# A change to a kernel

A Trainium2 kernel in Tile. Each change is traced through the code before it is run; then its result is given, and at the end why.

## The inputs

From the reference program:

~~~python
D_MODEL = 2048
BATCH = 1
SEQ = 256
DEPTH = 1
DEC_BATCH = 8
DEC_SEQ = 8
PAST_LEN = 256
PAGE_SIZE = 128
N_MEM = 256
FOX_HEADS = 8
FOX_HEAD_DIM = 128
FOX_WIDTH = FOX_HEADS * FOX_HEAD_DIM
Q_BLOCK = 128
SSD_HEADS = 16
SSD_HEAD_DIM = 64
SSD_WIDTH = SSD_HEADS * SSD_HEAD_DIM
SSD_GROUPS = 2
SSD_HEADS_PER_GROUP = SSD_HEADS // SSD_GROUPS
SSD_STATE = 128
SSD_CHUNK = 128
CONV_WIDTH = 4
CONV_DIM = SSD_WIDTH + 2 * SSD_GROUPS * SSD_STATE
MIX_WIDTH = FOX_WIDTH + SSD_WIDTH
XATTN_HEADS = 4
XATTN_HEAD_DIM = 128
XATTN_WIDTH = XATTN_HEADS * XATTN_HEAD_DIM
D_FF = 5632
FFN_RESIDUAL = 0.5
EPS = 1e-6
IN_SPLITS = (FOX_WIDTH, 2 * FOX_WIDTH, 3 * FOX_WIDTH, 3 * FOX_WIDTH + FOX_HEADS,
             3 * FOX_WIDTH + FOX_HEADS + SSD_WIDTH,
             3 * FOX_WIDTH + FOX_HEADS + SSD_WIDTH + CONV_DIM)
IN_PROJ_WIDTH = IN_SPLITS[-1] + SSD_HEADS
kernel_name = "fox_ssd_parallel_heads_macaron_decode_step"
~~~

The reference program's inputs, by name, type and shape:

~~~text
x_prompt: float32 [1, 256, 2048]
x_sample: float32 [8, 8, 2048]
cache_fox_k: float32 [1, 20, 128, 8, 128]
cache_fox_v: float32 [1, 20, 128, 8, 128]
cache_fox_logf: float32 [1, 20, 128, 8]
cache_mem_k: float32 [1, 8, 256, 4, 128]
cache_mem_v: float32 [1, 8, 256, 4, 128]
state_ssm: float32 [1, 8, 16, 64, 128]
state_conv: float32 [1, 8, 3, 1536]
page_table: int32 [8, 2]
mem_prompt: float32 [1, 256, 2048]
ffn1_norm: float32 [1, 2048]
ffn1_w_gate: float32 [1, 2048, 5632]
ffn1_w_up: float32 [1, 2048, 5632]
ffn1_w_down: float32 [1, 5632, 2048]
mix_norm: float32 [1, 2048]
w_in: float32 [1, 2048, 5656]
fox_b_f: float32 [1, 8]
fox_q_norm: float32 [1, 128]
fox_k_norm: float32 [1, 128]
conv_w: float32 [1, 4, 1536]
conv_b: float32 [1, 1536]
ssd_dt_bias: float32 [1, 16]
ssd_A_log: float32 [1, 16]
ssd_D: float32 [1, 16]
ssd_out_norm: float32 [1, 1024]
w_out: float32 [1, 2048, 2048]
xattn_norm: float32 [1, 2048]
mem_norm: float32 [1, 2048]
xattn_w_q: float32 [1, 2048, 512]
xattn_w_kv: float32 [1, 2048, 1024]
xattn_q_norm: float32 [1, 128]
xattn_k_norm: float32 [1, 128]
xattn_w_o: float32 [1, 512, 2048]
ffn2_norm: float32 [1, 2048]
ffn2_w_gate: float32 [1, 2048, 5632]
ffn2_w_up: float32 [1, 2048, 5632]
ffn2_w_down: float32 [1, 5632, 2048]
~~~

## The kernel

This version passes the check below. Parts that the changes do not touch are left out, as marked.

~~~python
from contextlib import ExitStack
import numpy as np
import concourse.bass as bass
from concourse import mybir
F32 = mybir.dt.float32
F32R = mybir.dt.float32r
I32 = mybir.dt.int32
AF = mybir.ActivationFunctionType
ALU = mybir.AluOpType
AX = mybir.AxisListType
PSUM = bass.MemoryType.PSUM
P = 128
D = 2048
KD = D // P
TP = 256
TS = 64
T = TP + TS
DFF = 5632
NF = DFF // P
FC = 4
NCH = NF // FC
H = 8
B = 8
XH = 4
NH = 16
NMEM = 256
EPS = 1e-6
NEG = -1e30
SCALE = 128.0 ** -0.5
V_G1, V_GM, V_GX, V_GE, V_G2 = 0, 16, 32, 48, 64
V_FQ, V_FK, V_XQ, V_XK = 80, 81, 82, 83
V_CW, V_CB, V_D, V_GO = 84, 132, 144, 152
V_BIAS, V_AL = 160, 161
NV = 162
C_ID, C_ONE, C_ID2, C_EPS, C_SGN, C_LOW, C_S2 = 0, 128, 256, 320, 321, 322, 323
NC0 = 351
C_MSK, C_MT, C_ES, C_M8, C_TM, C_BM, C_BB = 0, 256, 576, 1088, 1096, 1104, 1112
NC1 = 1144
def constants():
    i = np.arange(P)
    c0 = np.zeros((P, NC0), np.float32)
    c0[:, C_ID:C_ID + P] = np.eye(P)
    c0[:, C_ONE:C_ONE + P] = 1.0
    c0[:, C_ID2:C_ID2 + 64] = np.concatenate([np.eye(64), np.eye(64)])
    c0[:, C_LOW] = np.where(i % 32 >= 16, -1.0, 0.0)
    c0[:, C_EPS] = EPS
    for h in range(H):
# ... lines 48 to 50 left out
    for j in range(4):
        c0[[32 * j, 32 * j + 16], C_S2 + 24 + j] = 1.0
    c0[:, C_SGN] = np.where(i < 32, -1.0, 1.0)
    c1 = np.zeros((P, NC1), np.float32)
    upper = np.where(i[None, :] > i[:, None], NEG, 0.0)
    c1[:, C_MSK + P:C_MSK + 256] = upper
    c1[:, C_MT:C_MT + P] = upper.T
    c1[:, C_MT + P:C_MT + 2 * P] = upper.T
    j = np.arange(TS)
    same = (j[:, None] // 8 == j[None, :] // 8) & (j[:, None] <= j[None, :])
    c1[:TS, C_MT + TP:C_MT + T] = np.where(same, 0.0, NEG)
    for u in range(4):
        for r in range(P):
            b, h = 4 * (u % 2) + r // 32, 4 * (u // 2) + (r // 8) % 4
            c1[b * 8 + h, C_ES + u * P + r] = -1.0
            c1[r, C_BB + u * 8 + b] = 1.0
    sc = np.ones(T)
    sc[[0]] = 0.0
    c2 = np.zeros((48, T), np.float32)
    c2[:8] = sc
    sc = np.ones(T)
    sc[[0, 128] + list(range(256, T, 8))] = 0.0
    c2[8:] = sc
    t = i % 8
    c1[:, C_M8:C_M8 + 8] = np.where(np.arange(8)[None, :] > t[:, None], NEG, 0.0)
    c1[:, C_TM:C_TM + 8] = np.where(np.arange(8)[None, :] == t[:, None], -1.0, 0.0)
    c1[:, C_BM:C_BM + 8] = np.where(np.arange(8)[None, :] == (i % 64 // 8)[:, None], 1.0, 0.0)
    return c0, c1, c2
class Layer:
    def __init__(self, ctx, tc, I, O):
        self.tc, self.nc, self.I, self.O = tc, tc.nc, I, O
        self.ctx = ctx
        self.slot, self.due, self.queue, self.at, self.regs = 0, {}, [], 0, {}
    def pool(self, name, bufs=1, side=None):
        return self.tc.tile_pool(name=name, bufs=bufs, side=side, reuse_waits="tile")
    def step(self, g):
        w = next(g, 0)
        if w:
            self.due.setdefault(self.slot + w, []).append(g)
    def spawn(self, g, after=1):
        self.due.setdefault(self.slot + after, []).append(g)
    def tick(self):
        self.slot += 1
        for g in self.due.pop(self.slot, []):
            self.step(g)
        if self.queue and self.slot >= self.at:
            gap, g = self.queue.pop(0)
            self.at = self.slot + gap
            self.step(g)
    def drain(self):
        while self.due or self.queue:
            self.tick()
    def load(self, dram):
        w = self.g.tile([P, 1024], F32, tag="wr", name="wr", bufs=WR_BUFS)
        self.nc.sync.dma_start(out=w, in_=dram)
        return w
    def unit(self, dram, parts=1):
        g = self.g
        with self.tc.high_priority(offset=AHEAD):
            w = self.load(dram)
            h = g.tile([P, 1024], F32R, tag="wh", name="wh", bufs=WH_BUFS)
            l = g.tile([P, 1024], F32R, tag="wl", name="wl", bufs=WH_BUFS)
            n = 1024 // parts
            for i in range(parts):
                c = slice(i * n, (i + 1) * n)
                self.split(h[:, c], l[:, c], w[:, c])
        return h, l
    def mm3(self, out, wh, wl, xh, xl, first, last):
        mm = self.nc.tensor.matmul
        mm(out=out, lhsT=wh, rhs=xh, start=first, stop=False)
        mm(out=out, lhsT=wh, rhs=xl, start=False, stop=False)
        mm(out=out, lhsT=wl, rhs=xh, start=False, stop=last)
    def first(self, ws, xh, xl, prepare):
        nc, g = self.nc, self.g
        ps = self.small(name="first")
        for i, w in enumerate(ws):
            h = g.tile([P, 1024], F32R, tag="wh", name="wh", bufs=WH_BUFS)
            l = g.tile([P, 1024], F32R, tag="wl", name="wl", bufs=WH_BUFS)
            for u in range(8):
                k, c = 8 * i + u, slice(u * P, (u + 2) * P)
                prepare(k)
                if u % 2 == 0:
# ... lines 133 to 136 left out
    def dense(self, units, xh, xl, ks, n=T, parts=1, ps=None):
        if ps is None:
            ps = self.ps.tile([P, 512], F32, tag="mm", name="mm", bufs=2)
# ... lines 140 to 151 left out
    def narrow(self, dram, xh, xl):
        nc, g = self.nc, self.g
        ps = self.ps.tile([P, 512], F32, tag="mm", name="mm", bufs=2)
        w = self.load(dram)
        for i in range(2):
            t = g.tile([P, 8, 2, 64], F32R, tag=("wh", "wl")[i], name="wn", bufs=WH_BUFS)
# ... lines 158 to 165 left out
    def small(self, cols=512, name="sm"):
        return self.ps.tile([P, cols], F32, tag="sm", name=name, bufs=4)
    def long(self, name):
        return self.ps.tile([P, 512], F32, tag="acc", name=name, bufs=2)
    def split(self, h, l, x, gain=None):
        nc = self.nc
        if gain is None:
            nc.scalar.copy(out=h, in_=x)
            nc.vector.tensor_tensor(out=l, in0=x, in1=h.bitcast(F32), op=ALU.subtract)
        else:
            nc.scalar.activation(out=h, in_=x, func=AF.Identity, scale=gain)
            nc.vector.scalar_tensor_tensor(out=l, in0=x, scalar=gain, in1=h.bitcast(F32), op0=ALU.mult,
                                           op1=ALU.subtract)
    def square_into(self, acc, x, first, n=T, eng=None, pool=None, bufs=2):
        nc = self.nc
        if first:
            nc.scalar.activation(out=acc, in_=x, func=AF.Square)
        else:
            s = (pool or self.g).tile([P, T], F32, tag="sq", name="sq", bufs=bufs)
            nc.scalar.activation(out=s[:, :n], in_=x, func=AF.Square)
            (eng or nc.gpsimd).tensor_tensor(out=acc, in0=acc, in1=s[:, :n], op=ALU.add)
    def rstd(self, acc, count, tag="r", n=T, pool=None, after=1):
        r = (pool or self.g).tile([P, T], F32, tag=tag, name=tag, bufs=1)
        self.spawn(self.rstd_steps(r, acc, count, n), after)
        return r
    def rstd_steps(self, r, acc, count, n):
        nc = self.nc
        ps = self.small(name="ssq")
        accs = acc if isinstance(acc, list) else [acc]
        for i, a in enumerate(accs):
            nc.tensor.matmul(out=ps[:, :n], lhsT=self.ones, rhs=a, start=i == 0, stop=i == len(accs) - 1)
        nc.scalar.activation(out=r[:, :n], in_=ps[:, :n], func=AF.Sqrt, bias=self.eps, scale=1.0 / count)
        nc.vector.reciprocal(out=r[:, :n], in_=r[:, :n])
        yield 0
    def new_x(self, pool=None):
        g = self.g
        self.xh = (pool or g).tile([P, KD, T], F32R, tag="xa", name="xh")
        self.xl = g.tile([P, KD, T], F32R, tag="xb", name="xl")
        self.acc = g.tile([P, T], F32, tag="acc", name="acc", bufs=2)
    def feed(self, m, x, gain):
        self.split(self.xh[:, m, :], self.xl[:, m, :], x, self.vec[:, gain + m:gain + m + 1])
        self.square_into(self.acc, x, m == 0)
    def ffn(self, x, wgu, wd, finish, pg0=None):
        nc = self.nc
        r = self.rstd(self.acc, D, after=1 if pg0 is None else 2)
        xh, xl = self.xh, self.xl
        with self.pool("ffn", 2) as fp:
# ... lines 213 to 227 left out
            for c in range(NCH):
                hh = fp.tile([P, FC, T], F32R, tag="hh", name="hh")
                hl = fp.tile([P, FC, T], F32R, tag="hl", name="hl")
                for j in range(FC):
                    m = c * FC + j
                    def up(parts=1):
                        return self.dense([wgu[1][m, 0], wgu[1][m, 1]], xh, xl, range(KD), T, parts)
                    def gated(pg):
                        a = fp.tile([P, T], F32, tag="a", name="a")
                        nc.vector.tensor_tensor(out=a, in0=pg[:, :T], in1=r, op=ALU.mult)
                        nc.scalar.activation(out=a, in_=a, func=AF.Silu)
                        return a
                    def both(a, pu, j):
                        u = fp.tile([P, T], F32, tag="u", name="u")
                        nc.vector.tensor_tensor(out=u, in0=pu[:, :T], in1=r, op=ALU.mult)
                        nc.vector.tensor_tensor(out=u, in0=u, in1=a, op=ALU.mult)
                        self.split(hh[:, j, :], hl[:, j, :], u)
# ... lines 245 to 256 left out
    def gates_in(self, ps, r):
        u = self.h.tile([P, T], F32, tag="v", name="u", bufs=2)[:48]
        self.nc.scalar.copy(out=u, in_=ps[64:112, :T])
        self.nc.vector.tensor_tensor(out=u, in0=ps[:48, :T], in1=u, op=ALU.add)
        self.nc.vector.tensor_tensor(out=u, in0=u, in1=r[:48], op=ALU.mult)
        return u
    def gates(self, u):
        nc, m = self.nc, self.h
        vec, sgn = self.vec, self.sgn
        R = 48
        tb = m.tile([P, 2], F32, tag="tb", name="tb")
# ... lines 268 to 270 left out
        e = m.tile([P, T], F32, tag="qk", name="e", bufs=4)[:R]
# ... lines 272 to 274 left out
        s = m.tile([P, T], F32, tag="qk", name="s", bufs=4)[:R]
# ... lines 276 to 279 left out
        s2 = m.tile([P, T], F32, tag="qk", name="s2", bufs=4)[:R]
# ... lines 281 to 293 left out
        lg = self.h.tile([P, T], F32, tag="qk", name="lg", bufs=4)
# ... lines 295 to 301 left out
        c2 = self.h.tile([P, T], F32, tag="v", name="c2", bufs=2)
# ... lines 303 to 306 left out
        yield 2
        nc.scalar.copy(out=self.hl[0:48], in_=st[0:48])
        nc.vector.tensor_tensor(out=self.hl[64:112], in0=st[0:48], in1=self.hl[0:48].bitcast(F32), op=ALU.subtract)
        for c in range(2):
            o = c * P
# ... lines 312 to 314 left out
        d = m.tile([P, B, 8], F32, tag="dts", name="dts")
        nc.vector.tensor_tensor(out=d[32:48], in0=av[:, :, 7:8].to_broadcast([16, B, 8]), in1=av, op=ALU.subtract)
        nc.scalar.activation(out=st[96:112, TP:T], in_=d[32:48].rearrange("p b t -> p (b t)"), func=AF.Exp)
        el = m.tile([P, 9], F32, tag="el", name="el")
        nc.scalar.activation(out=el[32:48, 0:1], in_=st[32:48, 255:256], func=AF.Exp)
        nc.scalar.activation(out=el[32:48, 1:9], in_=av[:, :, 7], func=AF.Exp)
        cd = m.tile([P, 9, 16], F32, tag="cdr", name="cdr")
# ... lines 322 to 324 left out
        pt = self.small(name="ptg")
        nt = self.nt
        for k in range(3):
            n = P if k < 2 else TS
            nc.tensor.transpose(pt[:n, k * 112:(k + 1) * 112], st[0:112, k * P:k * P + n], self.ident[0:112, 0:112])
        nc.vector.tensor_copy(out=nt[:, 0:2, :], in_=pt[:, 0:224].rearrange("p (k c) -> p k c", k=2))
        nc.vector.tensor_copy(out=nt[0:TS, 2, :], in_=pt[0:TS, 224:336])
        na = self.na
        nc.vector.tensor_scalar(out=na[:, 0:2, :], in0=nt[:, 0:2, 32:48], scalar1=-1.0, scalar2=None, op0=ALU.mult)
        nc.vector.tensor_scalar(out=na[0:TS, 2, :], in0=nt[0:TS, 2, 32:48], scalar1=-1.0, scalar2=None, op0=ALU.mult)
        for rows in (slice(0, TS), slice(TS, P)):
            nc.scalar.activation(out=self.es[rows], in_=nt[0:TS, 2, 32:48], func=AF.Exp)
        pc = self.small(name="pcd")
        nc.tensor.matmul(out=pc[:, 0:144], lhsT=self.ones[32:48, :], rhs=cd[32:48].rearrange("p b h -> p (b h)"),
                         start=True, stop=True)
        nc.vector.tensor_copy(out=self.cd.rearrange("p b h -> p (b h)"), in_=pc[:, 0:144])
        nc.vector.tensor_tensor_scan(out=self.cp[0:64], data0=self.ones[0:64, 0:1].to_broadcast([64, 264]),
                                     data1=self.lfp[0:64], initial=0.0, op0=ALU.mult, op1=ALU.add)
        yield 2
        pc = self.small(name="pct")
        es = self.c1[0:64, C_ES:C_ES + 512]
        for pr in range(4):
            nc.tensor.matmul(out=pc[:, pr * 8:pr * 8 + 8], lhsT=es[:, pr * P:(pr + 1) * P], rhs=self.cp[0:64, 256:264],
                             start=True, stop=True)
        t = m.tile([P, 4, 8], F32, tag="ctt", name="ctt")
        nc.vector.tensor_tensor(out=t, in0=pc[:, 0:32].rearrange("p (a t) -> p a t", t=8),
                                in1=self.c1[:, C_TM:C_TM + 8].unsqueeze(1).to_broadcast([P, 4, 8]), op=ALU.mult)
        nc.vector.tensor_reduce(out=self.ct, in_=t, axis=AX.X, op=ALU.add)
    def conv(self, j, ps, r):
        nc, s, vec = self.nc, self.s, self.vec
        raw = s.tile([P, 347], F32, tag="raw", name="raw", bufs=2)
# ... lines 356 to 364 left out
        a = s.tile([P, T], F32, tag="cva", name="cva", bufs=2)
# ... lines 366 to 373 left out
            nc.vector.scalar_tensor_tensor(out=as_, in0=sm[:, :, i:i + 8], scalar=w[i], in1=as_, op0=ALU.mult,
                                           op1=ALU.add)
        dst = self.xs[:, j, :] if j < 8 else self.bc[:, j - 8, :]
        nc.scalar.activation(out=dst, in_=a, func=AF.Silu)
    def blocks(self):
        return ((0, P), (P, P), (TP, TS))
    def bc_prep(self):
        nc, s = self.nc, self.s
        self.bn = s.tile([P, 2, 256], F32, tag="bn", name="bn")
        self.bs = s.tile([P, 256], F32, tag="bs", name="bs")
        for k, (o, n) in enumerate(self.blocks()):
            pt = self.small(name="ptb")
            for gr in range(2):
                nc.tensor.transpose(pt[:n, gr * P:(gr + 1) * P], self.bc[:, gr, o:o + n], self.ident)
            if k < 2:
                nc.scalar.copy(out=self.bn[:, k, :], in_=pt[:, 0:256])
            else:
                nc.scalar.copy(out=self.bs[0:TS], in_=pt[0:TS, 0:256])
                nc.scalar.copy(out=self.bs[TS:P], in_=pt[0:TS, 0:256])
        self.cb = s.tile([P, 2, T], F32, tag="cb", name="cb")
        self.cm, self.yo = [], []
        for gr in range(2):
            cm = s.tile([P, B, TS], F32, tag="cm", name="cm", bufs=2)
            nc.gpsimd.memset(cm, 0.0)
            self.cm.append(cm)
            dg = cm.rearrange("p b t -> p (b t)")
            dst = bass.AP(dg.tensor, dg.offset, [list(dg.ap[0]), [TS + 8, B], [1, 8]])
            nc.gpsimd.tensor_copy(out=dst, in_=self.bc[:, 2 + gr, TP:T].rearrange("p (b t) -> p b t", t=8))
        yield 1
        for gr in range(2):
            pt = self.small(name="pcb")
            for o, n in self.blocks():
                nc.tensor.matmul(out=pt[:n, o:o + n], lhsT=self.bc[:, gr, o:o + n], rhs=self.bc[:, 2 + gr, o:o + n],
                                 start=True, stop=True)
            nc.scalar.copy(out=self.cb[:, gr, 0:TP], in_=pt[:, 0:TP])
            nc.scalar.copy(out=self.cb[0:TS, gr, TP:T], in_=pt[0:TS, TP:T])
    def group(self, gr):
        nc, s = self.nc, self.s
        self.xdt = xdt = s.tile([P, 3, 512], F32, tag="xdt", name="xdt")
# ... lines 413 to 420 left out
        xe = []
        for k, n in ((2, TS), (0, P), (1, P)):
            t = s.tile([P, 512], F32, tag="xde", name="xde", bufs=2)
            xe.append(t)
            nc.gpsimd.tensor_tensor(
                out=t[:n].rearrange("p (h q) -> p h q", q=64),
                in0=xdt[:n, k, :].rearrange("p (h q) -> p h q", q=64),
                in1=self.nt[:n, k, 96 + 8 * gr:104 + 8 * gr].unsqueeze(2).to_broadcast([n, 8, 64]), op=ALU.mult)
            if k == 2:
                self.xx = xx = s.tile([P, 512], F32R, tag="xx", name="xx")
                nc.scalar.copy(out=xx[0:TS], in_=t[0:TS])
                nc.vector.tensor_tensor(out=xx[TS:P], in0=t[0:TS], in1=xx[0:TS].bitcast(F32), op=ALU.subtract)
        yield 2
        sl = slice(gr * 512, (gr + 1) * 512)
        self.hs = hs = s.tile([P, 512], F32, tag="hs", name="hs")
        ps = self.small(name="pst")
        nc.tensor.matmul(out=ps, lhsT=self.bn[:, 0, gr * P:(gr + 1) * P], rhs=xe[1], start=True, stop=True)
        nc.scalar.copy(out=hs, in_=ps)
        h1 = s.tile([P, 512], F32, tag="xde", name="h1", bufs=2)
        nc.gpsimd.tensor_tensor(out=h1.rearrange("p (h q) -> p h q", q=64), in0=hs.rearrange("p (h q) -> p h q", q=64),
                                in1=self.cd[:, 0, 8 * gr:8 * gr + 8].unsqueeze(2).to_broadcast([P, 8, 64]),
                                op=ALU.mult)
        yield 1
        ps = self.small(name="pst")
        nc.tensor.matmul(out=ps, lhsT=self.bn[:, 1, gr * P:(gr + 1) * P], rhs=xe[2], start=True, stop=True)
        nc.vector.tensor_tensor(out=h1, in0=h1, in1=ps, op=ALU.add)
        nc.sync.dma_start(out=self.O["p_ssm"][:, sl], in_=h1)
    def sample_read(self, gr, b0):
        nc, s = self.nc, self.s
        bs = (b0, b0 + 1)
        ss = []
        for b in bs:
            ss.append(s.tile([P, 512], F32, tag="ss", name="ss", bufs=5))
            nc.sync.dma_start(out=ss[-1], in_=self.I["sst"][b, gr])
        yield 2
        if b0 == 0:
            self.pyo = self.long("pyo")
        for n, b in enumerate(bs):
            nc.tensor.matmul(out=self.pyo[64 * n:64 * n + 64], lhsT=self.cm[gr][:, b, :], rhs=ss[n], start=b0 == 0,
                             stop=b0 == B - 2)
        gs = slice(gr * P, (gr + 1) * P)
        bb = []
        for n, b in enumerate(bs):
            mask = self.c1[:, C_BM + b:C_BM + b + 1]
            bh = s.tile([P, P], F32R, tag="bh", name="bh", bufs=2)
            bl = s.tile([P, P], F32R, tag="bl", name="bl", bufs=2)
            bb.append((bh, bl))
            nc.vector.tensor_scalar(out=bh, in0=self.bs[:, gs], scalar1=mask, scalar2=None, op0=ALU.mult)
            nc.vector.scalar_tensor_tensor(out=bl[:TS], in0=self.bs[:TS, gs], scalar=mask[:TS],
                                           in1=bh[:TS].bitcast(F32), op0=ALU.mult, op1=ALU.subtract)
            sv = ss[n].rearrange("p (h q) -> p h q", q=64)
            nc.gpsimd.tensor_tensor(
                out=sv, in0=sv, in1=self.cd[:, 1 + b, 8 * gr:8 * gr + 8].unsqueeze(2).to_broadcast([P, 8, 64]),
                op=ALU.mult)
        yield 1
        for n, b in enumerate(bs):
            bh, bl = bb[n]
            ps = self.small(name="pss")
            nc.tensor.matmul(out=ps, lhsT=bh, rhs=self.xx, start=True, stop=False)
            nc.tensor.matmul(out=ps, lhsT=bl[:TS], rhs=self.xx[:TS], start=False, stop=True)
            nc.vector.tensor_tensor(out=ss[n], in0=ss[n], in1=ps, op=ALU.add)
            nc.sync.dma_start(out=self.O["s_ssm"][b, gr], in_=ss[n])
            if n == 0:
                yield 1
        if b0 == B - 2:
            yo = s.tile([P, 512], F32, tag="cm", name="yo", bufs=2)
            self.yo.append(yo)
            nc.vector.tensor_tensor(
                out=yo.rearrange("p (h q) -> p h q", q=64), in0=self.pyo.rearrange("p (h q) -> p h q", q=64),
                in1=self.es[:, 8 * gr:8 * gr + 8].unsqueeze(2).to_broadcast([P, 8, 64]), op=ALU.mult)
    def ssd_heads(self, j):
        nc, s = self.nc, self.s
        gr = j // 4
        e = s.tile([P, P], F32, tag="ebc", name="ebc", bufs=2)
        ws = []
        for hh in range(2):
            h = 2 * j + hh
            pa = self.small(name="pa")
            nc.tensor.matmul(out=pa[:, :T], lhsT=self.sel[:, 8 + h:9 + h].to_broadcast([P, P]), rhs=self.hl,
                             start=True, stop=True)
            w = s.tile([P, T], F32, tag="w", name="w", bufs=4)
            ws.append(w)
            nc.vector.tensor_tensor(out=w, in0=pa[:, :T], in1=self.c1[:, C_MT:C_MT + T], op=ALU.add)
            rows = slice(64 * hh, 64 * hh + 64)
            nc.scalar.activation(out=e[rows], in_=pa[rows, P:TP], func=AF.Exp)
            for k, (o, n) in enumerate(self.blocks()):
                nc.scalar.activation(out=w[:n, o:o + n], in_=w[:n, o:o + n], func=AF.Exp, bias=self.na[:n, k, h:h + 1])
        yield 1
        for w in ws:
            nc.gpsimd.tensor_tensor(out=w[:, 0:TP], in0=w[:, 0:TP], in1=self.cb[:, gr, 0:TP], op=ALU.mult)
            nc.gpsimd.tensor_tensor(out=w[:TS, TP:T], in0=w[:TS, TP:T], in1=self.cb[:TS, gr, TP:T], op=ALU.mult)
        po = self.small(name="po")
        j4 = j % 4
        nc.tensor.matmul(out=po[:, 0:P], lhsT=self.hs[:, j4 * P:(j4 + 1) * P], rhs=self.bc[:, 2 + gr, P:TP], start=True,
                         stop=True)
        nc.vector.tensor_tensor(out=e, in0=po[:, 0:P], in1=e, op=ALU.mult)
        yield 1
        py = self.small(name="py")
        cs = [slice(64 * (2 * j4 + hh), 64 * (2 * j4 + hh) + 64) for hh in range(2)]
        for k, (o, n) in enumerate(self.blocks()):
            for hh, w in enumerate(ws):
                nc.tensor.matmul(out=py[64 * hh:64 * hh + 64, o:o + n], lhsT=self.xdt[:n, k, cs[hh]],
                                 rhs=w[:n, o:o + n], start=True, stop=k < 2)
        for hh in range(2):
            nc.tensor.matmul(out=py[64 * hh:64 * hh + 64, TP:T], lhsT=self.yo[gr][:, cs[hh]],
                             rhs=self.c0[:, C_ID2:C_ID2 + 64], start=False, stop=True)
        y = self.xs[:, j, :]
        nc.vector.scalar_tensor_tensor(out=y, in0=y, scalar=self.vec[:, V_D + j:V_D + j + 1], in1=py[:, :T],
                                       op0=ALU.mult, op1=ALU.add)
        nc.gpsimd.tensor_tensor(out=y[:, P:TP], in0=y[:, P:TP], in1=e, op=ALU.add)
    def gate(self, j, ps, r, between=None):
        nc = self.nc
        z = self.f.tile([P, T], F32, tag="z", name="z", bufs=2)
        nc.vector.tensor_tensor(out=z, in0=ps[:, :T], in1=r, op=ALU.mult)
        if between:
            between()
        nc.scalar.activation(out=z, in_=z, func=AF.Silu)
        y = self.xs[:, j, :]
        nc.vector.tensor_tensor(out=y, in0=y, in1=z, op=ALU.mult)
    def head_norms(self, vs, gains, outs, spare, n=T):
        nc, g = self.nc, self.g
        pss = self.small(name="pss4")
        sq = [spare(), spare()] + [g.tile([P, T], F32, tag="sq", name="sq", bufs=2) for _ in range(2)]
        for s, v in zip(sq, vs):
            nc.scalar.activation(out=s[:, :n], in_=v, func=AF.Square)
        for i, s in enumerate(sq):
            nc.tensor.matmul(out=pss[32 * i:32 * i + 32, :n], lhsT=self.ones[:, 0:32], rhs=s[:, :n], start=True,
                             stop=True)
        rr = g.tile([P, T], F32, tag="sq", name="rr", bufs=2)
        rh = g.tile([P, T], F32R, tag="sq", name="rh", bufs=2)
# ... lines 551 to 557 left out
        for i, (v, gn, o) in enumerate(zip(vs, gains, outs)):
            pb = self.small(name="pbn")
            nc.tensor.matmul(out=pb[:, :n], lhsT=self.sel[:, 24 + i:25 + i].to_broadcast([P, P]), rhs=rs[:, :n],
                             start=True, stop=True)
            nc.vector.scalar_tensor_tensor(out=o, in0=v, scalar=gn, in1=pb[:, :n], op0=ALU.mult, op1=ALU.mult)
    def softmax_rows(self, pool, x, n, tag):
        nc = self.nc
        mx = pool.tile([P, 4], F32, tag=tag + "mx", name=tag + "mx", bufs=2)
        for i, (src, dst) in enumerate(x):
            nc.vector.tensor_reduce(out=mx[:, i:i + 1], in_=src, axis=AX.X, op=ALU.max, negate=True)
        for i, (src, dst) in enumerate(x):
            nc.scalar.activation(out=dst, in_=src, func=AF.Exp, bias=mx[:, i:i + 1], accum_out=mx[:, 2 + i:3 + i])
        nc.vector.reciprocal(out=mx[:, 2:2 + len(x)], in_=mx[:, 2:2 + len(x)])
        for i, (src, dst) in enumerate(x):
            nc.vector.tensor_scalar(out=dst, in0=dst, scalar1=mx[:, 2 + i:3 + i], scalar2=None, op0=ALU.mult)
    def fox_heads(self, hs, qk, vv):
        gk = self.vec[:, V_FK:V_FK + 1]
        yield from self.head_norms(qk, (self.gq, gk, self.gq, gk), qk,
                                   lambda: self.h.tile([P, 384], F32, tag="l", name="sql", bufs=2))
        yield 1
        for n, h in enumerate(hs):
            self.spawn(self.fox_prompt(h, qk[2 * n], qk[2 * n + 1], vv[n]), 1 + 2 * n)
    def fox_prompt(self, h, q, k, v):
# ... lines 581 to 587 left out
        vn = m.tile([P, TP], F32, tag="vn", name="vn", bufs=2)
        nc.scalar.copy(out=vn, in_=pv[:, 0:TP])
        nc.scalar.copy(out=self.vs[:TS, h, :], in_=pv[:TS, TP:TP + P])
        sc = self.small(name="sc")
        neg = self.sel[:, h:h + 1].to_broadcast([P, P])
        nc.tensor.matmul(out=sc[:, 0:P], lhsT=q[:, 0:P], rhs=k[:, 0:P], start=True, stop=False)
        nc.tensor.matmul(out=sc[:, 0:P], lhsT=neg, rhs=self.hl[:, 0:P], start=False, stop=True)
        nc.tensor.matmul(out=sc[:, P:384], lhsT=q[:, P:TP], rhs=k[:, 0:TP], start=True, stop=False)
        nc.tensor.matmul(out=sc[:, P:384], lhsT=neg, rhs=self.hl[:, 0:TP], start=False, stop=True)
        l = m.tile([P, 384], F32, tag="l", name="l", bufs=2)
        msk = self.c1[:, C_MSK:C_MSK + 256]
        for i, sl in enumerate((slice(0, P), slice(P, 384))):
            nc.vector.scalar_tensor_tensor(out=l[:, sl], in0=sc[:, sl], scalar=self.nt[:, i, h:h + 1],
                                           in1=msk[:, P - i * P:256], op0=ALU.add, op1=ALU.add)
# ... lines 602 to 604 left out
        pt = self.small(name="ppt")
        for i in range(3):
            nc.tensor.transpose(pt[:, i * P:(i + 1) * P], l[:, i * P:(i + 1) * P], self.ident)
        p = m.tile([P, 384], F32, tag="pt", name="pt", bufs=1)
        nc.scalar.copy(out=p, in_=pt[:, 0:384])
        yield 1
        po = self.small(name="pof")
        nc.tensor.matmul(out=po[:, 0:TP], lhsT=vn[:, 0:P], rhs=p[:, 0:TP], start=True, stop=False)
        nc.tensor.matmul(out=po[:, P:TP], lhsT=vn[:, P:TP], rhs=p[:, TP:384], start=False, stop=True)
        self.split(self.fh[:, h, 0:TP], self.fl[:, h, 0:TP], po[:, 0:TP])
    def fox_past(self):
        nc, m = self.nc, self.m
        ix = m.tile([P, 2], I32, tag="ix", name="ix")
        pt = self.I["pt"]
        nc.gpsimd.dma_start(out=ix[0:64], in_=bass.AP(pt.tensor, pt.offset, [[2, 8], [0, 8], [1, 2]]))
        fx = m.tile([P, 2], F32, tag="fx", name="fx")
# ... lines 621 to 623 left out
        for j in range(2):
            iu = m.tile([P, 1], mybir.dt.uint32, tag="iu%d" % j, name="iu")
# ... lines 626 to 628 left out
    def page(self, b, j):
        if (b, j) not in self.regs:
            self.regs[b, j] = self.nc.sync.value_load(self.pgs[0:1, 2 * b + j:2 * b + j + 1], min_val=0,
                                                      max_val=self.npool - 1)
        return self.regs[b, j]
    def fox_unit(self, u):
        nc, f = self.nc, self.f
        qm, ptm, pnm = self.qm, self.ptm, self.pnm
        hf, b0 = u // 2, 4 * (u % 2)
        hs = slice(4 * hf, 4 * hf + 4)
        kt, vp = [], []
        def load_k(i):
            t = f.tile([P, 4, 264], F32, tag="kt", name="kt", bufs=4)
            for j in range(2):
                nc.sync.dma_start(
                    out=t[:, :, j * P:(j + 1) * P],
                    in_=self.I["ck"][bass.ds(self.page(b0 + i, j), 1), :, hf * 512:(hf + 1) * 512].rearrange(
                        "o d (h s) -> d (o h) s", h=4))
            o = 8 * (b0 + i)
            nc.gpsimd.tensor_copy(out=t[:, :, 256:264], in_=self.ks[:, hs, o:o + 8])
            kt.append(t)
        def load_v(i):
            t = f.tile([P, 2, 512], F32, tag="vt", name="vt", bufs=4)
            for j in range(2):
                nc.sync.dma_start(out=t[:, j, :], in_=self.I["cv"][bass.ds(self.page(b0 + i, j), 1), hf].rearrange(
                    "o s c -> s (o c)"))
            vp.append(t)
        load_k(0)
        load_k(1)
# ... lines 658 to 666 left out
        sc = self.long("scs")
        nc.tensor.matmul(out=sc[:, 0:264], lhsT=self.c1[0:64, C_ES + u * P:C_ES + (u + 1) * P], rhs=self.cp[0:64, :],
                         start=True, stop=False)
        for h in range(4):
            for i in range(4):
                nc.tensor.matmul(out=sc[32 * i:32 * i + 32, 0:264], lhsT=qm[:, 4 * i + h, :], rhs=kt[i][:, h, :],
                                 start=False, stop=h == 3)
            if h == 1:
                load_v(0)
                yield 1
        load_v(1)
        l = f.tile([P, 264], F32, tag="ls", name="ls", bufs=1)
        nc.vector.tensor_scalar(out=l, in0=sc[:, 0:264], scalar1=self.ct[:, u:u + 1], scalar2=None, op0=ALU.add)
        nc.vector.tensor_tensor(out=l[:, 256:264], in0=l[:, 256:264], in1=self.c1[:, C_M8:C_M8 + 8], op=ALU.add)
        self.softmax_rows(f, [(l, l)], 1, "fs")
        pe = f.tile([P, 8, 8], F32, tag="pe", name="pe", bufs=1)
        nc.vector.tensor_tensor(out=pe, in0=l[:, 256:264].unsqueeze(1).to_broadcast([P, 8, 8]),
                                in1=self.c1[:, C_BB + u * 8:C_BB + u * 8 + 8].unsqueeze(2).to_broadcast([P, 8, 8]),
                                op=ALU.mult)
        yield 2
        load_v(2)
        load_v(3)
        pt = self.small(name="pts")
# ... lines 690 to 701 left out
        for h in range(4):
            nc.tensor.matmul(out=po[:, 0:P], lhsT=pnm[0:64, h, :], rhs=self.vs[0:64, 4 * hf + h, :], start=h == 0,
                             stop=False)
        for j in range(2):
            for h in range(4):
                for i in range(4):
                    nc.tensor.matmul(out=po[32 * i:32 * i + 32, 0:P], lhsT=ptm[:, j, 4 * i + h, :],
                                     rhs=vp[i][:, j, h * P:(h + 1) * P], start=False, stop=j == 1 and h == 3)
        os_ = f.tile([P, P], F32, tag="os", name="os", bufs=1)
        nc.scalar.copy(out=os_, in_=po[:, 0:P])
        yield 1
        pt2 = self.small(name="pt2")
# ... lines 714 to 718 left out
    def mixer(self, x1):
        nc, I, O, vec = self.nc, self.I, self.O, self.vec
        xh, xl = self.xh, self.xl
        r = self.rstd(self.acc, D)
        with self.pool("m") as m:
            self.m = m
            self.c1 = m.tile([P, NC1], F32, tag="c1", name="c1")
            nc.scalar.dma_start(out=self.c1, in_=I["c1"])
            self.gq = m.tile([P, 1], F32, tag="gq", name="gq")
            nc.vector.tensor_scalar(out=self.gq, in0=vec[:, V_FQ:V_FQ + 1], scalar1=SCALE, scalar2=None, op0=ALU.mult)
            self.rowh = m.tile([P, 1], F32, tag="rowh", name="rowh")
            nc.scalar.dma_start(out=self.rowh[0:64], in_=I["rowh"])
            self.pgs = m.tile([1, 16], I32, tag="pgs", name="pgs")
            nc.scalar.dma_start(out=self.pgs, in_=I["pt"].rearrange("a b -> (a b)").unsqueeze(0))
            self.npool = I["ck"].shape[0]
            self.xs = m.tile([P, 8, T], F32, tag="xs", name="xs")
            self.fh = m.tile([P, H, T], F32R, tag="fh", name="fh")
            self.fl = m.tile([P, H, T], F32R, tag="fl", name="fl")
            self.qs = m.tile([P, H, TS], F32, tag="qs", name="qs")
            self.ks = m.tile([P, H, TS], F32, tag="ks", name="ks")
            self.vs = m.tile([P, H, P], F32, tag="vs", name="vs")
            self.acy = m.tile([P, T], F32, tag="acy", name="acy")
            self.st = m.tile([P, T], F32, tag="st", name="st")
            self.hl = m.tile([P, T], F32R, tag="hl", name="hl")
            self.nt = m.tile([P, 3, 112], F32, tag="nt", name="nt")
            self.na = m.tile([P, 3, 16], F32, tag="na", name="na")
            self.es = m.tile([P, 16], F32, tag="es", name="es")
            self.cd = m.tile([P, 9, 16], F32, tag="cdb", name="cdb")
            self.ct = m.tile([P, 4], F32, tag="ct", name="ct")
            self.lfp = m.tile([P, 264], F32, tag="lfp", name="lfp")
            self.cp = m.tile([P, 264], F32, tag="cp", name="cp")
# ... lines 750 to 752 left out
            def proj(i):
                return self.dense([I["win"][i, 0], I["win"][i, 1]], xh, xl, range(KD))
            def heads(pr):
                qk, vv = [], []
                for h in (2 * pr, 2 * pr + 1):
                    for n in range(3):
                        p = proj(12 + 3 * h + n)
                        t = hp.tile([P, T], F32, tag="qk" if n < 2 else "v", name="qkv", bufs=4 if n < 2 else 2)
                        nc.vector.tensor_tensor(out=t, in0=p[:, :T], in1=r, op=ALU.mult)
                        (qk if n < 2 else vv).append(t)
                    nc.sync.dma_start(out=O["fox_v"][h], in_=t)
                self.spawn(self.fox_heads((2 * pr, 2 * pr + 1), qk, vv))
            with self.pool("h") as hp:
                self.h = hp
                with self.pool("s") as s:
                    self.s = s
                    self.bc = s.tile([P, 4, T], F32, tag="bc", name="bc")
                    self.spx = s.tile([P, 12, B, 3], F32, tag="spx", name="spx")
                    nc.scalar.dma_start(out=self.spx, in_=I["scv"])
                    self.cvo = s.tile([P, 12, 9, 3], F32, tag="cvo", name="cvo")
# ... lines 773 to 789 left out
                with self.pool("f") as f:
                    self.f = f
                    self.qm = f.tile([P, 16, 32], F32, tag="qm", name="qm")
                    self.ptm = f.tile([P, 2, 16, 32], F32, tag="ptm", name="ptm")
                    self.pnm = f.tile([P, 4, P], F32, tag="pnm", name="pnm")
# ... lines 795 to 799 left out
                    s0 = f.tile([P, 2, 4, T], F32R, tag="s0", name="s0")
                    s1 = [None]
                    def split_y(j):
                        if j == 4:
                            s1[0] = self.g.tile([P, 2, 8, T], F32R, tag="xb", name="s1")
                        t = s0 if j < 4 else s1[0]
                        self.split(t[:, 0, j % 4, :], t[:, 1, j % 4, :], self.xs[:, j, :],
                                   vec[:, V_GO + j:V_GO + j + 1])
                    for j in range(8):
                        ps = proj(36 + j)
                        if j < 7:
                            self.gate(j, ps, r)
                            if j < 4:
                                split_y(j)
                            self.square_into(self.acy, self.xs[:, j, :], j == 0)
                    self.gate(7, ps, r, lambda: (split_y(4), split_y(5)))
                    last = self.g.tile([P, T], F32, tag="acc", name="acc", bufs=2)
                    nc.scalar.activation(out=last, in_=self.xs[:, 7, :], func=AF.Square)
                    split_y(6)
                    split_y(7)
                    yh = [(s0 if j < 4 else s1[0])[:, 0, j % 4, :] for j in range(8)]
                    yl = [(s0 if j < 4 else s1[0])[:, 1, j % 4, :] for j in range(8)]
                    ry = self.rstd([self.acy, last], 1024, tag="ry", pool=m)
                    self.x = x = self.g.tile([P, KD, T], F32, tag="xa", name="x2")
                    for k in range(0, KD, 4):
                        nc.scalar.dma_start(out=x[:, k:k + 4, :], in_=x1[k:k + 4].rearrange("k p t -> p k t"))
                    for mm in range(KD):
                        ps = self.dense([I["wo"][1, mm]], yh, yl, range(8),
                                        ps=self.small() if mm in (0, 1) else None)
                        t = f.tile([P, T], F32, tag="z", name="ot", bufs=2)
                        nc.vector.tensor_tensor(out=t, in0=ps[:, :T], in1=ry, op=ALU.mult)
                        nc.vector.tensor_tensor(out=x[:, mm, :], in0=x[:, mm, :], in1=t, op=ALU.add)
                    self.drain()
            self.xr = self.tc.tile_pool(name="xr", bufs=1, side="right")
            self.xrp = self.xr.__enter__()
            self.mpc = self.tc.tile_pool(name="mem", bufs=1, side="right")
# ... lines 836 to 843 left out
    def memory(self, q):
        nc, a = self.nc, self.mp
        if q == 0:
            self.mh = a.tile([P, KD, NMEM], F32R, tag="mh", name="mh")
            self.ml = a.tile([P, KD, NMEM], F32R, tag="ml", name="ml")
            self.macc = a.tile([P, NMEM], F32, tag="macc", name="macc")
        t = a.tile([P, 4, NMEM], F32, tag="mraw", name="mraw", bufs=1)
        nc.scalar.dma_start(out=t, in_=self.I["mem"][:, 4 * q:4 * q + 4, :])
        for i in range(4):
            k = 4 * q + i
            self.split(self.mh[:, k, :], self.ml[:, k, :], t[:, i, :], self.vec[:, V_GE + k:V_GE + k + 1])
            self.square_into(self.macc, t[:, i, :], k == 0, NMEM)
    def memory_rms(self, a):
        nc, acc = self.nc, self.macc
        self.mr = self.rstd(acc, D, tag="rm", n=NMEM, pool=a)
        self.mc = a.tile([P, 2], F32, tag="mc", name="mc")
        yield 1
        pm = self.small(name="pmr")
        for i in range(2):
            nc.tensor.matmul(out=pm[:, i:i + 1], lhsT=acc[:, i * P:(i + 1) * P], rhs=self.ones[:, 0:1], start=True,
                             stop=True)
        nc.scalar.activation(out=self.mc, in_=pm[:, 0:2], func=AF.Sqrt, bias=self.eps, scale=1.0 / D)
        nc.vector.reciprocal(out=self.mc, in_=self.mc)
    def x_sample(self, a, gi):
        nc = self.nc
        mk, mv = [], []
        def load_k(b4):
            kt = a.tile([P, 1024], F32, tag="mkv", name="mk", bufs=5)
            nc.sync.dma_start(out=kt, in_=self.I["mk"][4 * gi + b4])
            mk.append(kt.rearrange("d (h s) -> d h s", h=XH))
        def load_v(b4):
            vt = a.tile([P, 1024], F32, tag="mkv", name="mv", bufs=5)
            nc.sync.dma_start(out=vt, in_=self.I["mv"][4 * gi + b4])
            mv.append(vt)
        for b4 in range(4):
            load_k(b4)
# ... lines 880 to 894 left out
        l = a.tile([P, NMEM], F32, tag="xl", name="xl", bufs=2)
# ... lines 896 to 899 left out
        pt = self.small(name="xpt")
# ... lines 901 to 914 left out
        os_ = a.tile([P, P], F32, tag="xos", name="xos", bufs=1)
        nc.scalar.copy(out=os_, in_=po[:, 0:P])
        yield 1
        pt2 = self.small(name="xpt2")
# ... lines 919 to 923 left out
    def x_scores(self, a, h):
        nc = self.nc
        sc = self.small(name="xps")
        for i in range(2):
            nc.tensor.matmul(out=sc[:, i * NMEM:(i + 1) * NMEM], lhsT=self.xq[:, h, i * P:(i + 1) * P],
                             rhs=self.km[:, h, :], start=True, stop=True)
        l = a.tile([P, 512], F32, tag="xpl", name="xpl", bufs=2)
        self.softmax_rows(a, [(sc[:, i * NMEM:(i + 1) * NMEM], l[:, i * NMEM:(i + 1) * NMEM]) for i in range(2)], 2, "xp")
        yield 2
        pt = self.small(name="xpp")
# ... lines 934 to 937 left out
        p = a.tile([P, 2, TP], F32, tag="xppt", name="xppt", bufs=XH)
        nc.scalar.copy(out=p.rearrange("p j t -> p (j t)"), in_=pt)
        self.pp[h] = p
    def x_values(self, h, p):
        nc = self.nc
        po = self.small(name="xpv")
        for j in range(2):
            nc.tensor.matmul(out=po[:, 0:TP], lhsT=self.vm[:, j, h * P:(h + 1) * P], rhs=p[:, j, :], start=j == 0,
                             stop=j == 1)
        self.split(self.ah[:, h, 0:TP], self.al[:, h, 0:TP], po[:, 0:TP])
    def cross(self):
        nc, I, O, vec, x = self.nc, self.I, self.O, self.vec, self.x
        xh, xl = self.xh, self.xl
        r = self.rstd(self.acc, D)
        with self.pool("xa") as a:
            gq = a.tile([P, 1], F32, tag="xgq", name="xgq")
            nc.vector.tensor_scalar(out=gq, in0=vec[:, V_XQ:V_XQ + 1], scalar1=SCALE, scalar2=None, op0=ALU.mult)
            gk = vec[:, V_XK:V_XK + 1]
            self.xq = xq = a.tile([P, XH, T], F32, tag="xq", name="xq")
            self.km = km = a.tile([P, XH, NMEM], F32, tag="km", name="km")
            self.vm = vm = a.tile([P, 2, 512], F32, tag="vm", name="vm")
            self.ah = a.tile([P, XH, T], F32R, tag="ah", name="ah")
            self.al = a.tile([P, XH, T], F32R, tag="al", name="al")
            self.xqm = a.tile([P, 16, 32], F32, tag="xqm", name="xqm")
            self.xptm = a.tile([P, 2, 16, 32], F32, tag="xptm", name="xptm")
# ... lines 963 to 970 left out
            def spare():
                return a.tile([P, 512], F32, tag="xpl", name="sql", bufs=2)
# ... lines 973 to 982 left out
            ps = [self.ps.tile([P, 512], F32, tag="mm", name="mmv", bufs=2) for _ in range(2)]
            for u in range(8):
                wh, wl = self.unit(I["wv"][u])
                for k2 in range(2):
                    k = 2 * u + k2
                    sl = slice(k2 * 512, (k2 + 1) * 512)
                    for i in range(2):
                        ts = slice(i * P, (i + 1) * P)
                        mm = nc.tensor.matmul
                        mm(out=ps[i], lhsT=self.mh[:, k, ts], rhs=wh[:, sl], start=k == 0, stop=False)
                        mm(out=ps[i], lhsT=self.mh[:, k, ts], rhs=wl[:, sl], start=False, stop=False)
                        mm(out=ps[i], lhsT=self.ml[:, k, ts], rhs=wh[:, sl], start=False, stop=k == KD - 1)
# ... lines 995 to 1016 left out
    def run(self):
# ... lines 1018 to 1020 left out
        self.ps = ctx.enter_context(tc.tile_pool(name="ps", bufs=1, space=PSUM))
        self.c0 = c0 = g.tile([P, NC0], F32, tag="c0", name="c0")
        self.vec = g.tile([P, NV], F32, tag="vec", name="vec")
# ... lines 1024 to 1027 left out
        x1 = nc.dram_tensor("x1_scratch", (KD, P, T), F32, kind="Internal").ap()
        self.new_x()
        with self.pool("x1") as xpool:
            x = xpool.tile([P, KD, T], F32, tag="x", name="x")
            warm = g.tile([P, T], F32, tag="sq", name="warm", bufs=2)
# ... lines 1033 to 1043 left out
            self.sel = g.tile([P, 28], F32R, tag="sel", name="sel")
            nc.vector.tensor_copy(out=self.sel, in_=c0[:, C_S2:C_S2 + 28])
            self.rs = g.tile([P, T], F32R, tag="rs", name="rs")
            def finish(m):
                nc.scalar.dma_start(out=x1[m], in_=x[:, m, :])
                if m == 0:
                    self.new_x()
                self.feed(m, x[:, m, :], V_GM)
            pg = self.first(ws, self.xh, self.xl, lambda k: self.split(
                self.xh[:, k, :], self.xl[:, k, :], x[:, k, :], self.vec[:, V_G1 + k:V_G1 + k + 1]))
            accs = [self.acc, g.tile([P, T], F32, tag="acc", name="acc", bufs=2)]
            def squares(k0, k1):
                for k in range(k0, k1):
                    self.square_into(accs[k % 2], x[:, k, :], k < 2, T, (nc.gpsimd, nc.vector)[k % 2], xpool, 6)
                yield 0
# ... lines 1059 to 1066 left out
        def out(m):
            nc.scalar.dma_start(out=O["y"][m], in_=x[:, m, :])
        self.ffn(x, (I["f2g"], I["f2u"]), I["f2d"], out)
        self.xr.__exit__(None, None, None)
def build(tc, I, O):
    with ExitStack() as ctx:
        Layer(ctx, tc, I, O).run()
WR_BUFS, WH_BUFS = 3, 3
AHEAD = 12
def lay_cols(w):
    k, m = w.shape
    return np.ascontiguousarray(w.reshape(k // P, P, m // P, P).transpose(2, 1, 0, 3).reshape(m // P, P, -1, 1024).transpose(0, 2, 1, 3))
def lay_down(w):
    return np.ascontiguousarray(w.reshape(NCH, FC, P, 8, 2, P).transpose(0, 3, 2, 4, 1, 5).reshape(NCH, 8, P, 1024))
def cols(v):
    return v.reshape(-1, P).T
def prepare(x_prompt, x_sample, cache_fox_k, cache_fox_v, cache_fox_logf, cache_mem_k, cache_mem_v, state_ssm,
# ... lines 1084 to 1088 left out
    I = {}
    xx = np.concatenate([x_prompt[0], x_sample.reshape(TS, D)])
# ... lines 1091 to 1133 left out
OUTS = {"y": (KD, P, T), "fox_k": (H, P, T), "fox_v": (H, P, T), "logf": (8, T), "p_ssm": (P, 1024),
# ... lines 1135 to 1153 left out
def kernel(**inputs):
# ... lines 1155 to 1159 left out
    I = {n: nc.dram_tensor(n + "_in", a.shape, mybir.dt.from_np(a.dtype), kind="ExternalInput").ap()
         for n, a in arrays.items()}
    O = {n: nc.dram_tensor(n + "_out", s, F32, kind="ExternalOutput").ap() for n, s in OUTS.items()}
# ... lines 1163 to 1167 left out
~~~

## The check

Each version is built for the chip and then run in the instruction-level simulator with its race detector on. The run must end, and the outputs must be finite and agree with the reference within bounds. A version can fail by a data race, a semaphore race, a deadlock, NaN or inf, wrong values, a read of memory that it has not written, or a refusal by the build. The simulator fills memory that was never written with NaN and refuses most reads of bytes that still belong to an earlier tile. Tile gives a tile its slot at its first write; tiles of one tag take their slots in the order in which the code first writes them, while other ready work may be reordered; a deadlock over slots is found when the kernel is built.

## Change 1, to the kernel above

~~~diff
--- before.py
+++ after.py
@@ -74,7 +74,7 @@
     t = i % 8
     c1[:, C_M8:C_M8 + 8] = np.where(np.arange(8)[None, :] > t[:, None], NEG, 0.0)
     c1[:, C_TM:C_TM + 8] = np.where(np.arange(8)[None, :] == t[:, None], -1.0, 0.0)
-    c1[:, C_BM:C_BM + 8] = np.where(np.arange(8)[None, :] == (i % 64 // 8)[:, None], 1.0, 0.0)
+    c1[:, C_BM:C_BM + 8] = np.where(np.arange(8)[None, :] % 4 == (i % 32 // 8)[:, None], 1.0, 0.0)
     return c0, c1, c2
 class Layer:
     def __init__(self, ctx, tc, I, O):
@@ -380,7 +380,7 @@
     def bc_prep(self):
         nc, s = self.nc, self.s
         self.bn = s.tile([P, 2, 256], F32, tag="bn", name="bn")
-        self.bs = s.tile([P, 256], F32, tag="bs", name="bs")
+        self.bs = bs = s.tile([P, 2, 256], F32R, tag="bs", name="bs")
         for k, (o, n) in enumerate(self.blocks()):
             pt = self.small(name="ptb")
             for gr in range(2):
@@ -388,8 +388,13 @@
             if k < 2:
                 nc.scalar.copy(out=self.bn[:, k, :], in_=pt[:, 0:256])
             else:
-                nc.scalar.copy(out=self.bs[0:TS], in_=pt[0:TS, 0:256])
-                nc.scalar.copy(out=self.bs[TS:P], in_=pt[0:TS, 0:256])
+                for hf in range(2):
+                    own = slice(32 * hf, 32 * hf + 32)
+                    for q in (hf, 1 - hf):
+                        nc.scalar.copy(out=bs[32 * q:32 * q + 32, hf, :], in_=pt[own, 0:256])
+                    for q in (2, 3):
+                        nc.vector.tensor_tensor(out=bs[32 * q:32 * q + 32, hf, :], in0=pt[own, 0:256],
+                                                in1=bs[own, hf, :].bitcast(F32), op=ALU.subtract)
         self.cb = s.tile([P, 2, T], F32, tag="cb", name="cb")
         self.cm, self.yo = [], []
         for gr in range(2):
@@ -427,9 +432,13 @@
                 in0=xdt[:n, k, :].rearrange("p (h q) -> p h q", q=64),
                 in1=self.nt[:n, k, 96 + 8 * gr:104 + 8 * gr].unsqueeze(2).to_broadcast([n, 8, 64]), op=ALU.mult)
             if k == 2:
-                self.xx = xx = s.tile([P, 512], F32R, tag="xx", name="xx")
-                nc.scalar.copy(out=xx[0:TS], in_=t[0:TS])
-                nc.vector.tensor_tensor(out=xx[TS:P], in0=t[0:TS], in1=xx[0:TS].bitcast(F32), op=ALU.subtract)
+                self.xx = xx = s.tile([P, 2, 512], F32R, tag="xx", name="xx")
+                for hf in range(2):
+                    own, other = slice(32 * hf, 32 * hf + 32), slice(32 - 32 * hf, 64 - 32 * hf)
+                    nc.scalar.copy(out=xx[own, hf, :], in_=t[own])
+                    nc.vector.tensor_tensor(out=xx[other, hf, :], in0=t[own], in1=xx[own, hf, :].bitcast(F32),
+                                            op=ALU.subtract)
+                nc.scalar.copy(out=xx[TS:P], in_=xx[0:TS].bitcast(F32))
         yield 2
         sl = slice(gr * 512, (gr + 1) * 512)
         self.hs = hs = s.tile([P, 512], F32, tag="hs", name="hs")
@@ -462,22 +471,17 @@
         bb = []
         for n, b in enumerate(bs):
             mask = self.c1[:, C_BM + b:C_BM + b + 1]
-            bh = s.tile([P, P], F32R, tag="bh", name="bh", bufs=2)
-            bl = s.tile([P, P], F32R, tag="bl", name="bl", bufs=2)
-            bb.append((bh, bl))
-            nc.vector.tensor_scalar(out=bh, in0=self.bs[:, gs], scalar1=mask, scalar2=None, op0=ALU.mult)
-            nc.vector.scalar_tensor_tensor(out=bl[:TS], in0=self.bs[:TS, gs], scalar=mask[:TS],
-                                           in1=bh[:TS].bitcast(F32), op0=ALU.mult, op1=ALU.subtract)
+            bb.append(s.tile([P, P], F32R, tag="bh", name="bh", bufs=2))
+            nc.vector.tensor_scalar(out=bb[-1], in0=self.bs[:, b // 4, gs].bitcast(F32), scalar1=mask, scalar2=None,
+                                    op0=ALU.mult)
             sv = ss[n].rearrange("p (h q) -> p h q", q=64)
             nc.gpsimd.tensor_tensor(
                 out=sv, in0=sv, in1=self.cd[:, 1 + b, 8 * gr:8 * gr + 8].unsqueeze(2).to_broadcast([P, 8, 64]),
                 op=ALU.mult)
         yield 1
         for n, b in enumerate(bs):
-            bh, bl = bb[n]
             ps = self.small(name="pss")
-            nc.tensor.matmul(out=ps, lhsT=bh, rhs=self.xx, start=True, stop=False)
-            nc.tensor.matmul(out=ps, lhsT=bl[:TS], rhs=self.xx[:TS], start=False, stop=True)
+            nc.tensor.matmul(out=ps, lhsT=bb[n], rhs=self.xx[:, b // 4, :], start=True, stop=True)
             nc.vector.tensor_tensor(out=ss[n], in0=ss[n], in1=ps, op=ALU.add)
             nc.sync.dma_start(out=self.O["s_ssm"][b, gr], in_=ss[n])
             if n == 0:
~~~

### Trace

1. Hunks in order.
 - constants: columns C_BM..C_BM+7 of c1 change from "b equals i%64//8" to "b%4 equals i%32//8".
 - bc_prep, allocation: tile bs goes from F32 [P,256] to F32R [P,2,256], tag "bs".
 - bc_prep, fill: two scalar copies out of PSUM tile "ptb" become, per half, two scalar copies and two vector subtracts on 32-row blocks.
 - group: xx goes from [P,512] to [P,2,512], tag "xx"; per half one copy and one subtract, then one copy of rows 0-63 to 64-127.
 - sample_read: tag "bl" (2 buffers) disappears, "bh" keeps 2; the two matmuls per sample into "pss" become one, with `rhs=self.xx[:, b // 4, :]`.
 No explicit semaphores; Tile makes them.

2. Mask against rows. For b=0, rows 0-7, 32-39, 64-71 and 96-103 hold 1.0. For b=5, b%4=1: rows 8-15 of every 32-row block. For b=7: rows 24-31 of each block. Tokens of sample b sit at `o:o+8` with o=8b, so within half b//4 they sit at 8*(b%4). Mask and half agree. In the printed lines C_BM is read only in sample_read.

3. bs by hand. hf=0: own=0:32; q=0 then q=1 take rounded B rows 0-31; q=2 and 3 take `pt[own] - bs[own,0]`. hf=1: own=32:64; q=1 first, then q=0, then the subtracts into blocks 2 and 3 from `bs[32:64,1]`. Is `bs[own, hf]` written before the subtract reads it? The first q is hf, which is exactly own, and Tile orders the read behind that write. Blocks 0 and 1 hold Bh, blocks 2 and 3 hold Bl, and all 8 (block, half) cells are written.

4. xx by hand. hf=0: own=0:32, other=32:64; block 0 holds xh and block 1 xl. hf=1: own=32:64, other=0:32; block 1 holds xh, block 0 xl. Rows 64-127 then repeat rows 0-63 for both halves, shape [64,2,512] on both sides. t rows 0-63 are written for n=TS just before, by the gpsimd multiply. Every cell of xx is written before the matmul.

5. The product. For hf=0 the blocks give Bh·xh, Bh·xl, Bl·xh, Bl·xl; for hf=1 the same four terms in another order. The sum is (Bh+Bl)(xh+xl), one term more than the old three. One matmul over K=128 with start and stop true covers ps [128,512], one bank of 2 KiB. Do the lost second matmul and its stop matter? `start=True, stop=True` closes the group alone. Values are sound.

6. Operand legality. Does a subtract have two SBUF inputs in different quadrants, the case the Trainium skill's VectorE page says can hang? In group, in0=t[own] and in1=xx[own] start in one quadrant. In bc_prep in0 is in PSUM, so there is one PSUM input and one SBUF tensor input. In sample_read there is one tensor input and a pointer scalar, both from partition 0. Starts are 0, 32, 64 and 96 with 32 rows, or 0 and 64 with 64. Scalar and vector both read "ptb", but Tile serializes same-bank pairs of two engines. The F32R operands of the matmul, bb[n] and xx, are written through F32R outputs; the final xx copy carries already rounded values.

7. Slots. "bh": two tiles per call, both first written before the yield and read by the matmuls after it; formerly the same count with the same lifetime. "xx": one buffer; group 1's write waits for the last group 0 matmul, as before. No new order among tags; the reads of xx and bs inside one step follow their writers.

8. Space: bs +1024, xx +2048, bl −1024, net +2048 bytes per partition. Pools g, m, h and s are open together. Is the total near 208 KiB = 212992? It is added up with sizes padded to 32.
 - g: wr, wh, wl 3×3×4096=36864; xa 20480; xb 20480; acc 2560; sq 2560; r 1280; c0 1408; vec 672; sel 128; rs 1280. Sum 87712.
 - m: c1 4576; gq, rowh, pgs 128; xs, fh, fl 30720; qs, ks, vs 8192; acy, st, hl 3840; nt 1344; na 192; es 64; cdb 576; ct 32; lfp, cp 2112; ix, fx, iu0, iu1 128; dts, el, cdr, ctt 1024; ry 1280. Sum 54208.
 - h: qk 5120; v 2560; tb 32; l 3072; vn 2048; pt 1536; a softmax tile pair about 64. Sum 14432. That vn and pt belong to h follows from tag "l" being shared with self.h.
 - Together 156352.

9. s before: bc 5120; spx 1152; cvo 1296; raw 2816; cva 2560; bn 2048; bs 1024; cb 2560; cm 4096; xdt 6144; xde 4096; xx 2048; hs 2048; ss 10240; bh 1024; bl 1024; ebc 1024; w 5120. Sum 55440, total 211792, 1200 under the limit. After: 57488, total 213840, 848 bytes over.

10. Can the total be tested against the passing kernel? Pool f takes the place of s: qm 2048; ptm 4096; pnm 2048; s0 10240; z 2560; kt 16896; vt 16384; ls 1056; fsmx 64; pe 256; os 512: 56160. Total 212512, 480 under 212992. So the old version fits in both phases, and the reckoning agrees with the limit.

11. What could undo it? The largest loose item is ry, 1280 bytes in m, first written after s closes; if m's room for it could be used during s, the total would be 212560 and fit. But m's tags share a pool that stays open below h and s, so its slot belongs to m throughout. Lines of mixer, group, conv, gates and run that are left out may hold further tiles, which could only raise the sum. The Trainium skill's SBUF page gives 224 KiB active less 16 KiB descriptor scratch, written as about 208 KiB, so 848 bytes is a thin excess.

12. Weighing. Masks, halves, products, operand rules and slots all close. The one fault found is that s, stacked on g, m and h, asks for 213840 bytes of 212992. The build would meet it before any run. The forecast is a refusal for lack of SBUF space, with doubt in the exact limit and in how m's late tile is counted.

Verdict before the run: the build refuses it (chance of passing: 40 in 100).

### Result

The version was refused by the build.

~~~text
ValueError: Not enough space for pool "s" with 56.15625 kb per partition, max_allocated=0 in MemoryType.SB. There was 55.15625 kb per partition left
  Pool allocated at kernel.py:771
  line 1168, in kernel: build(tc, I, O)
  line 1076, in build: with ExitStack() as ctx:
~~~

## Trying a fix

Steps 8 to 12 found this fault: pool "s" asks 56.15625 kb per partition and 55.15625 kb is left, so 1024 bytes are missing. A repair can free that below s; `ry`, 1280 bytes of m, serves only the phase of pool f and can live there.

~~~diff
--- before.py
+++ after.py
@@ -824,5 +824,5 @@
                     yh = [(s0 if j < 4 else s1[0])[:, 0, j % 4, :] for j in range(8)]
                     yl = [(s0 if j < 4 else s1[0])[:, 1, j % 4, :] for j in range(8)]
-                    ry = self.rstd([self.acy, last], 1024, tag="ry", pool=m)
+                    ry = self.rstd([self.acy, last], 1024, tag="ry", pool=f)
                     self.x = x = self.g.tile([P, KD, T], F32, tag="xa", name="x2")
                     for k in range(0, KD, 4):
~~~

Pool m shrinks by 1280 bytes, so s finds 57760 bytes for its 57504. Pool f grows by the same 1280 that m gives up, so it fits wherever it fitted before. The printed reads of `ry` and the `drain` lie inside f. Tile orders its write behind any earlier use of those bytes. What remains is a likely small doubt over left-out lines and over a value or operand fault in the new products, which the refusal hid. Chance of passing: 88 in 100.

The patched version passed the check.

The run confirms that s now fits and that f holds `ry` too; the patched version was not run on a chip. The patch cures the fault for the check and keeps every hunk of change 1. It gives up only the separate place of `ry`: its first write may now wait for earlier uses of the bytes it takes. By the printed lines `acy`, of the same size, could move likewise.

## Why change 1 failed

The build sizes an SBUF pool from its tags, each taking `bufs` slots of the largest tile padded to 32 bytes, a language rule. Pool "m" is opened before "s" and is still open, so it keeps room for a tile first written after "s" closes.

Before the change "s" needed 57504−2048 = 55456 bytes and fitted with 1024 to spare. That slack protected the passing kernel.

On a chip. The build refuses this version, so no program exists and nothing reaches a chip.

The trace in hindsight. Steps 8 to 11 decided it, by the right cause. Step 9's "cvo 1296" is false: 12·9·3·4 = 1296 pads to 1312, so "Sum 55440" is 55456 and "57488" is 57504, the message's figure. "1200 under the limit" is 1024, and "848 bytes over" (848 again in step 11) is 1024. On step 8's limit the totals move too: 211792 is 211968, 213840 (steps 9 and 12) is 214016, and step 11's 212560 is 212736, which still fits. Against step 8's limit 212992, the space taken outside "s" is 156512, not "156352"; the other 160 bytes are not in printed lines. Step 10's total of 212512 becomes 212672 and its "480 under" 320, for the printed "f" tiles. Step 8's softmax entry of "about 64" and its placing of vn and pt in h, whose pool is bound in left-out lines, were guesses. The result settles step 11's doubt: the late `ry` counted against "s", and in the patched version moving it from m to f made room.

To carry over. When a change widens or adds tiles in a nested SBUF pool, add every tag of that pool and of each SBUF pool still open, its `bufs` times its largest tile padded to 32 bytes, and count tiles of an open outer pool even if they are first written after the inner pool closes.
